# A change to a kernel

A Trainium2 kernel in raw Bass. Each change is traced through the code before it is run; then its result is given, and at the end why.

## The inputs

From the reference program:

~~~python
D_MODEL = 2048
BATCH = 1
SEQ = 256
DEPTH = 1
D_MIX = D_MODEL
D_RNN = D_MIX // 2
RNN_BLOCKS = 16
RNN_BLOCK = D_RNN // RNN_BLOCKS
CONV_WIDTH = 4
LRU_C = 8.0
MLA_HEADS = 8
QK_NOPE = 128
QK_ROPE = 64
V_HEAD = 128
D_ATT = MLA_HEADS * V_HEAD
Q_LORA = 512
KV_LORA = 512
ROPE_THETA = 10000.0
Q_BLOCK = 128
EPS = 1e-6
IN_SPLITS = (D_RNN, D_RNN, Q_LORA, KV_LORA, QK_ROPE, D_ATT)
D_IN = D_RNN + D_RNN + Q_LORA + KV_LORA + QK_ROPE + D_ATT
ADA_SCALE = 0.5
DEPTH_2 = 2
CHUNK = 64
N_A_LAYERS = DEPTH_2 // 2
N_B_LAYERS = DEPTH_2 - N_A_LAYERS
HEAD_DIM = 128
A_HEADS = D_MODEL // (2 * HEAD_DIM)
A_QK_WIDTH = A_HEADS * 2 * HEAD_DIM
A_V_WIDTH = A_HEADS * 2 * HEAD_DIM
B_HEADS = D_MODEL // HEAD_DIM
B_WIDTH = B_HEADS * HEAD_DIM
ROT_DIM = HEAD_DIM // 4
ROPE_THETA_2 = 500000.0
D_FF = 256 * ((8 * D_MODEL // 3 + 255) // 256)
CONV_WIDTH_2 = 3
_drawn_inputs = setup_inputs
def setup_inputs(seed=0):
    out = dict(first_inputs(seed))
    for name, value in second_inputs(seed + 1).items():
        if name != "x":
            out[name + "_2"] = value
    return out
def setup_inputs(seed=0):
    import zlib
    import numpy as np
    out = dict(_drawn_inputs(seed))
    spreads = {}
    factors = {'conv_b': 4.911,
     'b_rg_a': 25.26,
     'b_rg_x': 8.0,
     'q_a_norm': 8.0,
     'kv_a_norm': 8.0,
     'q_norm_nope': 8.0,
     'q_norm_rope': 8.0,
     'k_norm_nope': 8.0,
     'k_norm_rope': 8.0,
     'ffn_norm_g_2': 3.305,
     'a_q_norm_g_2': 3.837,
     'a_k_norm_g_2': 4.109,
     'a_lambda_k2_2': 44.482,
     'a_subln_g_2': 3.412,
     'kv_norm_g_2': 16.426,
     'ffn_conv_b_2': 8.0}
    for name, (base, spread) in spreads.items():
        noise = np.random.default_rng([zlib.crc32(name.encode()), seed]).standard_normal(out[name].shape)
        drawn = base * np.exp(spread * noise) if base else spread * noise
        out[name] = __import__('jax').numpy.asarray(drawn.astype(out[name].dtype))
    for name, factor in factors.items():
        out[name] = (out[name] * factor).astype(out[name].dtype)
    return out
~~~

## The kernel

This version passes the check below. Parts that the changes do not touch are left out, as marked.

~~~python
from contextlib import ExitStack, contextmanager
import numpy as np
import concourse.bass as bass
from concourse import mybir
F32 = mybir.dt.float32
F32R = mybir.dt.float32r
BF16 = mybir.dt.bfloat16
I32 = mybir.dt.int32
ALU = mybir.AluOpType
ACT = mybir.ActivationFunctionType
AX_X = mybir.AxisListType.X
LN_EXP = "natural_log_exp_and_others"
P = 128
TOK = 256
D = 2048
KT = D // P
# ... lines 17 to 28 left out
FT = D_FF // P
GROUP = FT // 2
# ... lines 31 to 42 left out
UK = 4
RING = 4
ADA_PARTS = [(0, 2), (2, 2), (4, 2), (6, 2), (8, 4), (12, 2), (14, 2)]
# ... lines 46 to 60 left out
ONE_RING, ONE_SPACE = 8, RING * UK * 512
ONE_SPAN, _at = [], 0
for _n in range(ONE_UNITS):
    _lora = _n < XR_AT and not any(q <= _n < q + 8 for q in QUARTER_AT)
    _size = LORA_COLS if _lora else UK * 256
    if _n == ONE_UNITS - 8:
        _at = ONE_SPACE // 2
    if _at + _size > ONE_SPACE:
# ... lines 69 to 84 left out
VEC = {}
# ... lines 86 to 118 left out
        self.sem, self.n, self.turn, self.per = sem, 0, None, 0
# ... lines 120 to 137 left out
class Tallies:
    def __init__(self, sems):
# ... lines 140 to 149 left out
        self.raw_in, self.unit_split = slots[:RING], slots[RING:]
# ... lines 151 to 161 left out
    def turns(self, eng, count, **per):
        names = SEMAPHORES + [f"{name}{s}" for name in ("raw_in", "unit_split") for s in range(RING)]
        with eng.Fori(0, count) as i:
# ... lines 165 to 169 left out
            assert moved == {k: v for k, v in per.items() if v}, f"a turn moves {moved}"
            for t, n in zip(self.all, start):
                t.n, t.turn = n + t.per * count, None
def splits(units):
    return {f"unit_split{s}": units // RING for s in range(RING)}
FIRST_SEMAPHORES = (
    ["zeroed", "ada_used", "mod_ready", "mod_read", "xm_ready", "half_out", "half_added", "lora_read", "w1_used",
     "one_turned_ready", "one_turned_read", "one_sums_ready", "one_sums_read", "one_sq_ready", "one_rs_ready",
     "one_scores_ready", "one_scores_read", "one_mixed_ready", "one_mixed_read", "one_heads_out", "rgw_zeroed", "pack_in",
     "ada_product"]
    + [f"ada_in{s}" for s in range(ADA_RING)] + [f"w1_in{s}" for s in range(ONE_RING)]
    + [f"bank_read{b}" for b in range(4)] + [f"gate_in{s}" for s in range(RING)])
class FirstBlock:
    def __init__(self, sems):
        (self.zeroed, self.ada_used, self.mod_ready, self.mod_read, self.xm_ready, self.half_out, self.half_added, self.lora_read, self.w1_used,
         self.turned_ready, self.turned_read, self.sums_ready, self.sums_read, self.sq_ready, self.rs_ready,
         self.scores_ready, self.scores_read, self.mixed_ready, self.mixed_read, self.heads_out, self.rgw_zeroed,
         self.pack_in, self.ada_product, *slots) = [Tally(s) for s in sems]
        self.ada_in, slots = slots[:ADA_RING], slots[ADA_RING:]
        self.w1_in, slots = slots[:ONE_RING], slots[ONE_RING:]
        self.bank_read, self.gate_in = slots[:4], slots[4:]
def ada_on_tensor(n):
    return n % KT >= ADA_SHARED.get(n // KT, KT)
def ada_taken(n):
    mine = ada_on_tensor(n)
    return sum(1 for m in range(n + 1) if ada_on_tensor(m) == mine)
N_VECTORS = len(VEC_ROWS) - 1 + 2 + 3 + 1
FIRST_PACK = 6
# ... lines 198 to 204 stand in the diff
        at = VEC[name]
        if name in ("q_norm_rope", "k_norm_rope"):
            for e in range(2):
                yield at // P, (at % P, 1, e * ROPE), t[name]
            continue
        src = t[name]
        if name == "conv_w":
            src = src.rearrange("l j (f p) -> (l j f) p", p=P)
        elif len(src.shape) == 1:
            src = src.rearrange("(f p) -> f p", p=P)
        else:
            src = src.rearrange("l (f p) -> (l f) p", p=P)
        yield at // P, (at % P, rows, 0), src
    for first, src in ((VEC_CONV_W, t["ffn_conv_w_2"].rearrange("l j (f p) -> (l j f) p", p=P)),
                       (VEC_CONV_B, t["ffn_conv_b_2"].rearrange("l (f p) -> (l f) p", p=P))):
        done, rows = 0, src.shape[0]
        while done < rows:
            n = min(rows - done, P - (first + done) % P)
            yield (first + done) // P, ((first + done) % P, n, 0), src[done:done + n, :]
            done += n
def program(nc, t, out, consts):
    ctx = ExitStack()
    with ctx:
        sems = [ctx.enter_context(nc.semaphore(n)) for n in SEMAPHORES]
        sems += [ctx.enter_context(nc.semaphore(f"{name}{s}")) for name in ("raw_in", "unit_split") for s in range(RING)]
        first_sems = [ctx.enter_context(nc.semaphore(n)) for n in FIRST_SEMAPHORES]
        def flat(tile):
            return tile.rearrange("p a b -> p (a b)")
        def sb(name, shape, dt=F32):
            return ctx.enter_context(nc.sbuf_tensor(name, [P, *shape], dt))
        def begin_at(name, step):
            skip = (step - nc.sbuf_base) % 256
            if skip:
                sb(name, [skip // 4])
# ... lines 239 to 246 stand in the diff
        epsc, tiny = sb("epsc", [1]), sb("tiny", [1])
        identb = sb("identb", [P], BF16)
        causalb = sb("causalb", [P], BF16)
        chunkb = sb("chunkb", [P], BF16)
        vcol = sb("vcol", [PACKS * P])
        mod = sb("mod", [48])
        cosA, sinA = sb("cosA", [TOK]), sb("sinA", [TOK])
        sp8 = sb("sp8", [3, 8])
        small = sb("small", [48])
        S = [sb(f"S{e}", [2, TOK]) for e in range(2)]
        positions = S[0].bitcast(I32)
        LR = nc.alloc_sbuf_tensor_at("LR", [P, 2, 2, 3 * P], F32R, offset=nc.sbuf_base - 4 * TOK * 4)
        sq = [sb(f"sq{e}", [2, TOK]) for e in range(2)]
        rs = sb("rs", [2, TOK])
# ... lines 261 to 276 stand in the diff
            def __call__(self, name, shape, dt=F32):
# ... lines 278 to 286 stand in the diff
        xc = nc.alloc_sbuf_tensor_at("xc", [P, 4, 2, TOK], F32, offset=base + 8 * TOK * 4)
        ri = nc.alloc_sbuf_tensor_at("ri", [P, 4, 2, 2 * TOK], F32, offset=base + 16 * TOK * 4)
        o = Overlay("pro_", tail)
        xrow = o("xrow", [2, D])
        ada = o("ada", [2 * D])
        packs = o("packs", [PACKS, P])
        o = Overlay("one_", tail)
        rgw = o("rgw", [2, 8, P])
        p1 = [o(f"p{e}", [3 * P]) for e in range(2)]
        pT1 = [o(f"pT{e}", [3 * P]) for e in range(2)]
        qn, kn = o("qn", [8, TOK]), o("kn", [8, TOK])
        v1 = o("v", [2, HEADS * V_DIM])
        qpe = o("qpe", [4, TOK])
        ssq = sb("ssq", [2, TOK])
        rx, rxT = sb("rx", [TOK]), sb("rxT", [2])
        kpe = sb("kpe", [TOK])
        cos1, sin1 = sb("cos1", [TOK]), sb("sin1", [TOK])
        xrp = sb("xrp", [2, 3 + TOK])
        ones_r = sb("ones_r", [P], F32R)
        tri_r = sb("tri_r", [P], F32R)
        o = Overlay("two_", tail)
        qA, kA, vA = o("q", [2, TOK]), o("k", [2, TOK]), o("v", [2, TOK])
        pA, wA, wTA = o("p", [2, 3 * P]), o("w", [3 * P]), o("wT", [3 * P])
        oA = o("o", [2, TOK])
        qturn, kturn = o("qturn", [2, TOK]), o("kturn", [2, TOK])
        o = Overlay("three_", tail)
        LB = [o(f"L{e}", [3 * P]) for e in range(2)]
# ... lines 314 to 320 stand in the diff
        ob = [o(f"ob{e}", [2, TOK]) for e in range(2)]
        acc = [ctx.enter_context(nc.psum_tensor(f"acc{b}", [P, 2, 512], F32)) for b in range(2)]
        sums = ctx.enter_context(nc.psum_tensor("sums", [P, 512], F32))
# ... lines 324 to 329 stand in the diff
        def bank(b):
            return acc[b // 2][:, b % 2, :]
        def unit_tiles(n):
            return w1[:, ONE_SPAN[n][0]:ONE_SPAN[n][0] + UK * 256].rearrange("p (k n) -> p k n", k=UK)
        def lora_rows(n):
            return w1[:, ONE_SPAN[n][0]:ONE_SPAN[n][0] + LORA_COLS]
        def col(name, k=0):
            at = VEC[name] + k
            return vcol[:, at:at + 1]
        def both(tile):
            return tile[:, :].unsqueeze(1).to_broadcast([P, 2, TOK])
        def two(bank):
            return bank[:, :].rearrange("p (a b) -> p a b", a=2)
        block = ctx.enter_context(nc.Block())
        @block.sync
        def _(sp):
            T = Tallies(sems)
            F = FirstBlock(first_sems)
            unit = [FIRST_SLOT]
            def load(*pieces):
                s = unit[0] % RING
                if unit[0] < RING + FIRST_SLOT:
                    sp.wait_ge(T.gate_used.sem, GATE_LOADS - RING + s + 1)
                else:
                    sp.wait_ge(*T.unit_split[s].next())
                unit[0] += 1
                for to, src in pieces:
                    sp.dma_start(to(raw[:, s, :]), src).then_inc(T.raw_in[s].sem, UNIT // len(pieces))
            def tiles(w, row, cols, rows=UK):
                return w[row:row + rows * P, cols].rearrange("(k p) n -> p k n", p=P)
            def whole(slot):
                return slot.rearrange("p (k n) -> p k n", k=UK)
            def pair(w, cols, blocks=KT, row=0):
                for k in range(0, blocks, UK):
                    n = min(UK, blocks - k)
                    load((lambda slot, n=n: slot[:, 0:n * 256].rearrange("p (k n) -> p k n", k=n),
                          tiles(w, row + k * P, cols, n)))
# ... lines 367 to 371 left out
            def ada_load(part, r):
                n = ada_loads[0]
                ada_loads[0] += 1
                k0, kn = ADA_PARTS[part]
# ... lines 376 to 378 left out
                sp.dma_start(aring[:, n % ADA_RING, 0:2 * kn * P].rearrange("p (s c) -> p s c", s=2),
                             w_ada[r * P:(r + 1) * P, 0:2 * D].rearrange("p (s c) -> p s c", s=2)[:, :, k0 * P:(k0 + kn) * P])\
# ... lines 381 to 392 left out
            def pair_load(col0, u):
                one_load((unit_tiles, tiles(w_in, u * UK * P, slice(col0, col0 + 256))))
            def quarter_load(i, u):
                pair_load((XR + 256 * i) if i < 4 else (GR + 256 * (i - 4)), u)
            def gate_load():
                n = gate_loads[0]
                gate_loads[0] += 1
                if n >= RING:
                    sp.wait_ge(T.gate_used.sem, n - RING + 1)
                r, c = n % KT, 2 * D + (n // KT) * GATE_COLS
                sp.dma_start(raw[:, n % RING, :], w_ada[r * P:(r + 1) * P, c:c + GATE_COLS])\
                  .then_inc(F.gate_in[n % RING].sem, 16)
# ... lines 405 to 439 left out
            for m, name in enumerate(("w_rg_a", "w_rg_x")):
                for b in range(2):
                    r = slice(64 * b, 64 * b + 64)
# ... lines 443 to 463 left out
            def output_product(w, row=0, blocks=KT):
                per = 2 * -(-blocks // UK)
                with T.turns(sp, 4, **splits(per)) as i:
                    for e in range(2):
                        pair(w, bass.ds(i * 512 + e * 256, 256), blocks, row)
            def woven_product(w):
                for rows in (range(0, KT - UK, UK), range(KT - UK, KT, UK)):
                    for e in range(2):
                        for k in rows:
                            load((whole, tiles(w, k * P, slice(e * 256, e * 256 + 256))))
# ... lines 474 to 477 left out
            for n in range(8):
                cols = slice(n * 256, (n + 1) * 256)
                pair(w_out, cols)
            def ffn(layer):
                up = t["ffn_w_up_2"][layer]
                for g in range(2):
                    with T.turns(sp, GROUP // 2, **splits(2 * UK)) as i:
                        for e in range(2):
                            for k in range(0, KT, UK):
                                load(*((lambda slot, z=z: whole(slot)[:, :, z * P:(z + 1) * P],
                                        tiles(up, k * P, bass.ds(i * 256 + (z * D_FF + (g * GROUP + e) * P), P)))
                                       for z in range(2)))
                    output_product(t["ffn_w_down_2"][layer], g * GROUP * P, GROUP)
# ... lines 491 to 497 left out
            for w, at in ((t["b_w_kv_2"], 0), (t["b_w_kv_2"], D), (t["b_w_q_2"][0], 0)):
                with T.turns(sp, B_HEADS // 4, **splits(8)) as i:
                    for e in range(2):
                        pair(w, bass.ds(i * 512 + (at + e * 256), 256))
# ... lines 502 to 504 left out
        def _(pool):
            F = FirstBlock(first_sems)
            for k0, kn in ADA_PARTS:
                pool.memset(ada[:, 2 * P * k0:2 * P * (k0 + kn)], 0.0).then_inc(F.zeroed.sem, 1)
            pool.wait_ge(F.turned_ready.sem, 1 + KT // 4 + 1)
            pool.memset(rgw[:, :, :, :], 0.0).then_inc(F.rgw_zeroed.sem, 1)
        @block.tensor
        def _(pe):
            T = Tallies(sems)
            F = FirstBlock(first_sems)
            units, pairs = [FIRST_SLOT], [0]
            def next_acc():
                a = acc[pairs[0] % 2]
                if pairs[0] >= 2:
                    pe.wait_ge(*T.acc_read.next())
                else:
                    take(2 * pairs[0], 2 * pairs[0] + 1)
                pairs[0] += 1
                return a
            def unit_product(a, right, k0, blocks, before=None, tokens_out=False):
                s = units[0] % RING
                units[0] += 1
                pe.wait_ge(*T.unit_split[s].next())
# ... lines 528 to 543 stand in the diff
            def pair(right, blocks=KT, before=None, after=None, acc_wait=True, tokens_out=False):
                a = next_acc()
                for n, k0 in enumerate(range(0, blocks, UK)):
                    unit_product(a, right, k0, blocks, before, tokens_out)
                    if after:
                        after(n)
            def feature_sums(src, weights, out, first=True, last=True):
                for e in range(2):
                    mm = pe.matmul(out, weights, src[:, e, :], start=first and e == 0, stop=last and e == 1)
                return mm
            pe.wait_ge(*T.const_in.next(16))
            pe.wait_ge(T.c_in.sem, 16)
            pe.transpose(turned[:, 0:KT], packs[0:KT, 0, :], cst[0:KT, 0:KT]).then_inc(F.turned_ready.sem, 1)
            pe.wait_ge(F.zeroed.sem, len(ADA_PARTS))
            for b in range(4):
                pe.matmul(bank(b), ident, ada[:, 2 * D - 512:2 * D], start=True, stop=False)
            pe.wait_ge(*T.x_in.next(16))
            pe.wait_ge(T.dve_step.sem, 1)
            for g in range(KT // 2 + 1):
                if g < KT // 2:
                    out, ready, read = ((turned, F.turned_ready, F.turned_read), (scores, F.scores_ready, F.scores_read))[g % 2]
                    if g != 1:
                        pe.wait_ge(*read.next())
                    for e in range(2):
                        for m in range(2):
                            at = 256 * e + P * m
                            mm = pe.transpose(out[:, at:at + P], xrow[:, m, (2 * g + e) * P:(2 * g + e + 1) * P], ident)
# ... lines 571 to 575 left out
            def turn_packs(first, last):
                pe.wait_ge(*F.turned_read.next())
                for n, k in enumerate(range(first, last)):
# ... lines 579 to 590 left out
            def mod_columns(part):
                pe.wait_ge(F.ada_used.sem, ada_taken(KT * part + ADA_SHARED.get(part, KT) - 1))
                pe.wait_ge(F.mod_read.sem, part)
                k0, kn = ADA_PARTS[part]
# ... lines 595 to 597 left out
                for n in range(2 * kn):
                    c, at = KT * (n // kn) + k0 + n % kn, (2 * k0 + n) * P
                    if part in ADA_SHARED:
                        mm = pe.matmul((scores, sums)[part][:, n * P:n * P + WIDE], ada[:, at:at + P], ones[:, 0:WIDE],
                                       start=False, stop=n == 2 * kn - 1)
                    else:
                        mm = pe.matmul(mixed[:, c:c + 1], ada[:, at:at + P], ones[:, 0:1], start=True, stop=True)
# ... lines 605 to 626 left out
            def two_tiles(out, right, k0, tokens_out=False, after=None):
                w = unit_tiles(one_unit())
                for j in range(2):
                    for k in range(UK):
                        x = right[:, k0 + k, :]
# ... lines 632 to 711 left out
            def latent_scores(hd):
                pe.wait_ge(*F.scores_read.next())
                r = ROPE * (hd % 2)
                for m in range(2):
                    q, w = slice(m * P, m * P + P), P * (m + 1)
                    at = m * P
                    pe.matmul(scores[:, at:at + w], qn[:, hd, q], kn[:, hd, 0:w], start=True, stop=False)
                    pe.matmul(scores[:, at:at + w], qpe[r:r + ROPE, hd // 2, q], kpe[r:r + ROPE, 0:w], start=False, stop=False)
                    mm = pe.matmul(scores[:, at + w - P:at + w], identb[:, :], causalb[:, :], start=False, stop=True)
# ... lines 721 to 727 left out
            def weigh(e, value, wT):
                at = e * TOK
                pe.matmul(mixed[:, at:at + TOK], value(0), wT[:, 0:TOK], start=True, stop=False)
                return pe.matmul(mixed[:, at + P:at + TOK], value(1), wT[:, TOK:TOK + P], start=False, stop=True)
# ... lines 732 to 774 left out
            def attention(slot):
                at = slot - 2
                if at % 2 == 0 and 0 <= at < 16:
                    latent_scores(at // 2)
                if at % 2 == 0 and 2 <= at < 18:
                    latent_turn(at // 2 - 1)
                if at >= 5 and (at - 5) % 4 == 0:
                    latent_out((at - 5) // 4)
# ... lines 783 to 838 left out
            def woven_product(meanwhile):
                T.lo_out.n += KT // 2
                ready, right = T.lo_out.n, lambda k: ys[:, k, :]
# ... lines 842 to 846 left out
                for k0 in range(0, KT - UK, UK):
                    unit_product(one, right, k0, KT)
                    meanwhile(0, k0 + UK)
                other = next_acc()
                for k0 in range(0, KT - UK, UK):
                    unit_product(other, right, k0, KT, before=lambda k: meanwhile(1, k))
                unit_product(one, right, KT - UK, KT, before=gated)
                unit_product(other, right, KT - UK, KT)
                with T.turns(pe, 3, acc_read=2, **splits(2 * KT // UK)):
                    for e in range(2):
                        pair(right)
            def residual_product(blocks=KT, stored=False, tiles=2, gates=None, meanwhile=None):
                T.lo_out.n += blocks // tiles
                ready = T.lo_out.n
                out = gates or {0: 2 // tiles, blocks - 2: 0}
                def gated(k):
                    if meanwhile and k >= blocks - 3:
# ... lines 864 to 866 left out
                def turn_out(e):
                    pe.wait_ge(*T.res_ready.next())
                    pe.wait_ge(*T.turned_read.next())
                    for j in range(2):
                        for m in range(2):
                            at = m * TOK + j * P
                            mm = pe.transpose(turned[:, at:at + P], fin[e][:, j, m * P:m * P + P], ident)
                    mm.then_inc(T.turned_ready.sem, 1)
                def two_pairs(first):
                    for e in range(2):
# ... lines 877 to 881 left out
                        pair(lambda k: ys[:, k, :], blocks, before=gated if first and e == 0 else None, after=after)
                per = dict(acc_read=2, **splits(2 * -(-blocks // UK)))
# ... lines 884 to 894 left out
            def diff_scores(c):
# ... lines 896 to 898 left out
                for m in range(2):
                    at, w = m * P, P * (m + 1)
                    pe.matmul(scores[:, at:at + w], qA[:, c, m * P:m * P + P], kA[:, c, 0:w], start=True, stop=False)
                    mm = pe.matmul(scores[:, at + w - P:at + w], identb[:, :], chunkb[:, :], start=False, stop=True)
# ... lines 903 to 918 left out
            def two_heads(first):
                for e in range(2):
# ... lines 921 to 938 left out
                    pair(lambda k: xs[:, k, :], before=None if live else normed, after=in_q)
                    pair(lambda k: xs[:, k, :], before=lambda k: diff_sums(0) if k == UK + 1 else None, after=in_k)
                    pair(lambda k: xs[:, k, :], after=in_v, tokens_out=True)
# ... lines 942 to 955 left out
            def ffn(last):
# ... lines 957 to 961 left out
                for g in range(2):
                    if g == 0:
                        pair(lambda k: xs[:, k, :], before=normed_by, after=lambda n: stream_sums() if n == 1 else None)
                        pair(lambda k: xs[:, k, :])
                    with T.turns(pe, GROUP // 2 - (g == 0), **splits(2 * UK), acc_read=2):
                        for e in range(2):
                            pair(lambda k: xs[:, k, :])
                    residual_product(GROUP, stored=g == 1 and last, tiles=1)
# ... lines 970 to 975 left out
            pair(lambda k: xs[:, k, :], before=normed_by, after=lambda n: stream_sums() if n == 1 else None)
            pair(lambda k: xs[:, k, :])
            for part in range(2):
                if part == 1:
                    tokens_roots(1 + 3 * A_HEADS + 2)
                with T.turns(pe, B_HEADS // 4 - 1, **splits(8), acc_read=2):
                    for e in range(2):
                        pair(lambda k: xs[:, k, :], tokens_out=part == 1)
            for e in range(2):
                pair(lambda k: xs[:, k, :], tokens_out=True)
# ... lines 986 to 1008 left out
            def two_query_pairs(first):
                for e in range(2):
# ... lines 1011 to 1020 left out
                    pair(lambda k: xs[:, k, :], before=normed if first and e == 0 else at_tile, after=after)
# ... lines 1022 to 1025 left out
            def last_heads(e, k):
                if (e, k) in ((0, UK), (1, 8)):
                    stick_out()
                if (e, k) == (0, UK):
                    stick_scores()
                if (e, k) in ((0, 3 * UK), (1, 4)):
                    stick_sums(e)
            woven_product(last_heads)
            ffn(True)
        @block.scalar
        def _(act):
            T = Tallies(sems)
            F = FirstBlock(first_sems)
            hi_count = [FIRST_SLOT]
            f = nc.scalar.activation
            def hi(n=1):
                for _ in range(n):
                    s = hi_count[0] % RING
                    act.wait_ge(*T.raw_in[s].next(UNIT))
                    if hi_count[0] >= RING + FIRST_SLOT:
                        act.wait_ge(*T.unit_used.next())
# ... lines 1047 to 1053 stand in the diff
                f(to[0], to[1], ACT.Copy).then_inc(T.hi_out.sem, 1)
            def root(width, n, to=None):
                act.wait_ge(*T.sums_ready.next())
                r = flat(rs[:, :, :])[:, 0:width] if to is None else to
                f(r, sums[:, 0:width], ACT.Ln, scale=1.0 / n, bias=epsc[:, 0:1]).then_inc(*T.sums_read.one())
                act.wait_ge(T.sums_read.sem, T.sums_read.now())
                f(r, r, ACT.Exp, scale=-0.5).then_inc(T.rs_ready.sem, 1)
            norms = [0]
            def norm_splits(n):
                for _ in range(n):
                    g = norms[0] % (KT // 2)
                    norms[0] += 1
                    split((xs[:, 2 * g:2 * g + 2, 0:TOK], tmp[g % 2][:, :, :]))
            act.preload_act_table(ACT.Silu)
            act.wait_ge(*F.turned_ready.next())
            f(small[:, 8:24], turned[:, 0:KT], ACT.Silu).then_inc(*F.turned_read.one())
            def vector_load(pack, part, src, landed):
                act.dma_start(packs[part[0]:part[0] + part[1], pack, part[2]:part[2] + src.shape[1]], src)\
                   .then_inc(landed.sem, 16)
            vectors = list(vector_loads(t))
            for v in vectors[:FIRST_PACK]:
                vector_load(*v, F.pack_in)
            act.preload_act_table_set(LN_EXP)
            for g in range(KT // 2):
# ... lines 1078 to 1082 left out
                f(flat(h[:, 2 * g:2 * g + 2, :]), here[:, :], ACT.Copy).then_inc(*read.one())
# ... lines 1084 to 1089 left out
            def columns(first, last):
                act.wait_ge(*F.turned_ready.next())
                for n, k in enumerate(range(first, last)):
                    r = PACK_ROWS[k]
                    w = f(vcol[:, k * P:k * P + r], turned[:, n * P:n * P + r], ACT.Copy)
# ... lines 1095 to 1104 left out
            for i in range(8):
                act.wait_ge(F.w1_used.sem, QUARTER_AT[0] + i + 1)
                f(flat(half[:, 2 * i:2 * i + 2, :]), (turned, sums)[i % 2][:, :], ACT.Copy).then_inc(F.half_out.sem, 1)
# ... lines 1108 to 1140 left out
            for n, (what, g) in enumerate(U_PAIRS):
# ... lines 1142 to 1150 left out
                else:
                    f(v1[:, :, 256 * g:256 * g + 256], bank(U_BANK[n]).rearrange("p (m c) -> p m c", m=2), ACT.Copy)\
# ... lines 1153 to 1178 left out
            def latent_turned(hd):
                act.wait_ge(*F.turned_ready.next())
                f(pT1[hd % 2][:, :], turned[:, 0:3 * P], ACT.Copy).then_inc(*F.turned_read.one())
            def att_split(it):
                act.wait_ge(F.mixed_read.sem, 4 + it)
                f(ys[:, 8 + 2 * it:10 + 2 * it, 0:TOK], tmp[0][:, :, :], ACT.Copy).then_inc(T.hi_out.sem, 1)
            def rnn_split(it):
                split((ys[:, 2 * it:2 * it + 2, 0:TOK], S[1][:, :, :]))
# ... lines 1187 to 1225 left out
            def turned_to(to, width=3 * P):
                act.wait_ge(*T.turned_ready.next())
                f(to, turned[:, 0:width], ACT.Copy).then_inc(*T.turned_read.one())
            def residual_product(units=8, squares=True, stored=False, ahead=0, table=True, woven=False):
                def store(e, at, before):
# ... lines 1231 to 1233 left out
                    act.dma_start(out[0].rearrange("(m p) n -> p m n", p=P)[:, :, at], ob[e][:, :, :])\
                       .then_inc((T.store0, T.store1)[e].sem, 16)
                def two_pairs(first, i=None):
                    for e in range(2):
                        hi(2 if first and woven else units // 2 - (ahead if first and e == 0 else 0))
                        if squares:
                            act.wait_ge(*T.res_ready.next())
                            tiles = slice(2 * e, 2 * e + 2) if first else bass.ds(i * 4 + (4 + 2 * e), 2)
                            f(sq[e][:, :, :], h[:, tiles, :], ACT.Square).then_inc(T.sq_ready.sem, 1)
                            split((xs[:, tiles, 0:TOK], tmp[e][:, :, :]))
                        if stored and first and e == 1:
                            store(0, slice(0, TOK), 16)
# ... lines 1246 to 1251 left out
                per = {f"raw_in{s}": units // RING * UNIT for s in range(RING)}
# ... lines 1253 to 1261 left out
                if stored:
                    store(1, slice(7 * TOK, 8 * TOK), 4 * 16)
# ... lines 1264 to 1278 left out
            def diff_out_split(tiles):
                split((ys[:, tiles, 0:TOK], tmp[0][:, :, :]))
            def two_heads(first, i=None):
                for e in range(2):
# ... lines 1283 to 1316 left out
                    if live:
                        diff_out_split(slice(0, 2) if first else bass.ds(i * 4 + (2 + 2 * e), 2))
# ... lines 1319 to 1332 left out
            diff_out_split(slice(14, 16))
            residual_product(table=False, woven=True)
            def ffn(last):
                def pair_of_tiles(tile, e, rooted=False):
# ... lines 1337 to 1343 left out
                    split((ys[:, tile, 0:TOK], tmp[e][:, 0:1, :]))
                for g in range(2):
                    if g == 0:
                        for e in range(2):
                            pair_of_tiles(slice(e, e + 1), e, rooted=e == 0)
# ... lines 1349 to 1351 left out
                    with T.turns(act, GROUP // 2 - skip, unit_used=8, for_act=2, split_me=2, raw_in0=2 * UNIT,
# ... lines 1353 to 1355 left out
                    last_one = g == 1 and last
                    residual_product(12, squares=g == 1 and not last, stored=last_one, ahead=RING if last_one else 0)
# ... lines 1358 to 1369 left out
            def stick_high(e):
                act.wait_ge(*T.breaks_ready.next())
                f(LR[:, e, 0, :], LB[e][:, :], ACT.Copy).then_inc(T.breaks_high.sem, 1)
# ... lines 1373 to 1387 left out
            def stick_split(tiles):
                split((ys[:, tiles, 0:TOK], tmp[0][:, :, :]))
# ... lines 1390 to 1414 left out
            stick_split(slice(12, 14))
            hi(1)
            stick_weights(0)
            stick_weights(1)
            hi(1)
            stick_split(slice(14, 16))
            T.turned_read.n += B_HEADS // 2
            residual_product(table=False, woven=True)
            ffn(True)
        @block.vector
        def _(dve):
            T = Tallies(sems)
            F = FirstBlock(first_sems)
            pairs = [0]
            tt, ts, stt = dve.tensor_tensor, dve.tensor_scalar, dve.scalar_tensor_tensor
            def step(op):
                op.then_inc(*T.dve_step.one())
            def own(tally=T.dve_step):
                dve.wait_ge(tally.sem, tally.now())
            unit = [FIRST_SLOT]
            def split_units(count=1):
                for _ in range(count):
# ... lines 1437 to 1444 stand in the diff
                pairs[0] += 1
                dve.wait_ge(*T.unit_used.next(units))
                dve.tensor_reduce(out_tiles, a[:, 0:tiles, :].rearrange("p t (b c) -> p t c b", b=2), axis=AX_X, op=ALU.add)\
                    .then_inc(*(T.dve_step if by else T.acc_read).one())
                own(T.dve_step if by else T.acc_read)
                if by == "rows":
                    tt(out_tiles, out_tiles, both(rx), ALU.mult).then_inc(*T.acc_read.one())
                if by == "partitions":
                    for m in range(2):
                        w = ts(out_tiles[:, m, :], out_tiles[:, m, :], rxT[:, m:m + 1], None, ALU.mult)
                    w.then_inc(*T.acc_read.one())
                if by:
                    own(T.acc_read)
            def roots_in():
                dve.wait_ge(*T.rs_ready.next())
            def tokens_roots():
                dve.wait_ge(*T.mixed_ready.next())
                dve.tensor_copy(rxT[:, :], mixed[:, 0:2]).then_inc(*T.mixed_read.one())
                own(T.mixed_read)
            def lo(to, src):
                dve.wait_ge(*T.hi_out.next())
                tt(to[:, :, TOK:2 * TOK], src, to[:, :, 0:TOK], ALU.subtract).then_inc(*T.lo_out.one())
            def norm(value, splits=()):
                for g in range(KT // 2 + 1):
# ... lines 1469 to 1474 left out
                    if g:
                        if g == KT // 2:
                            own(T.split_me)
                        lo(xs[:, 2 * g - 2:2 * g, :], tmp[(g - 1) % 2][:, :, :])
# ... lines 1479 to 1492 left out
            def ada_rows(part, r0, r1):
                k0, kn = ADA_PARTS[part]
                here = ada[:, 2 * P * k0:2 * P * (k0 + kn)]
# ... lines 1496 to 1502 left out
            def modulated(part):
                k0, kn = ADA_PARTS[part]
                b_ada = vcol[:, VEC["b_ada"]:VEC["b_ada"] + 2 * KT]
                here = [tile.rearrange("p (s k) -> p s k", s=2)[:, :, k0:k0 + kn]
# ... lines 1507 to 1512 left out
                tt(*here, ALU.add).then_inc(*F.mod_read.one())
                own(F.mod_read)
                scales = mod[:, KT + k0:KT + k0 + kn]
                step(ts(scales, scales, 1.0, None, ALU.add))
                own()
                for k in range(k0, k0 + kn):
# ... lines 1519 to 1522 left out
            def normed_tiles(g):
                two_tiles = slice(2 * g, 2 * g + 2)
                step(tt(xm[:, two_tiles, :], h[:, two_tiles, :], rs[:, 0, :].unsqueeze(1).to_broadcast([P, 2, TOK]), ALU.mult))
# ... lines 1526 to 1536 left out
            def quarter_out(q, i):
                dve.wait_ge(F.w1_used.sem, QUARTER_AT[q] + i + 1)
                here = half[:, 2 * i:2 * i + 2, :]
                tt(here, two((turned, sums)[i % 2]), here, ALU.add).then_inc(F.half_added.sem, 1)
# ... lines 1541 to 1544 left out
            tt(small[:, 0:1], col("a_lambda_q1_2"), col("a_lambda_k1_2"), ALU.mult)
            tt(small[:, 1:2], col("a_lambda_q2_2"), col("a_lambda_k2_2"), ALU.mult).then_inc(*T.cols_ready.one())
# ... lines 1547 to 1561 left out
            step(ts(turns_of[:, :, :], turns_of[:, :, :], ROUND, ROUND, ALU.add, ALU.subtract))
# ... lines 1563 to 1591 left out
            step(tt(s_, e_, p_, ALU.mult))
            ada_rows(3, 2, 3)
            own()
            step(tt(s2, s_, s_, ALU.mult))
# ... lines 1596 to 1616 left out
            step(tt(small[:, 4:5], small[:, 3:4], small[:, 2:3], ALU.subtract))
# ... lines 1618 to 1635 left out
            def rotate(x, m, turned_x, cos, sin, ready, read):
                dve.wait_ge(*ready.next())
                tt(m, turned_x, sin, ALU.mult).then_inc(*read.one())
                step(tt(x, x, cos, ALU.mult))
                own()
                return tt(x, x, m, ALU.add)
# ... lines 1642 to 1654 left out
            def rnn_in(it):
# ... lines 1656 to 1662 left out
                tt(xrp[:, :, 3:3 + TOK], out.rearrange("p (a b) -> p a b", a=2), half[:, 2 * it:2 * it + 2, :], ALU.add)\
# ... lines 1664 to 1689 left out
            def gate_row():
# ... lines 1691 to 1695 left out
                dve.wait_ge(F.gate_in[n % RING].sem, 16 * (n // RING + 1))
                c = small[:, 8 + r:9 + r]
                if r == 0:
                    w = ts(gate_sum[:, :], raw[:, n % RING, :], c, None, ALU.mult)
                else:
                    own(T.gate_used)
                    w = stt(gate_sum[:, :], raw[:, n % RING, :], c, gate_sum[:, :], ALU.mult, ALU.add)
# ... lines 1703 to 1745 left out
            def rnn_squares(it):
# ... lines 1747 to 1749 left out
                step(tt(a2[:, :, :], a, a, ALU.mult))
# ... lines 1751 to 1754 left out
                step(tt(ix, ix, xc[:, it, :, :], ALU.mult))
            def rnn_scan(it):
# ... lines 1757 to 1759 left out
                step(tt(ix, ix, one_minus[it][:, :, :], ALU.mult))
# ... lines 1761 to 1765 left out
            def att_out(g):
                dve.wait_ge(F.bank_read[GA_BANK[g]].sem, GA_READ[g])
                dve.wait_ge(*F.mixed_ready.next())
                tt(tmp[0][:, :, :], two(mixed), S[0][:, :, :], ALU.mult).then_inc(*F.mixed_read.one())
            def att_lo(it):
                lo(ys[:, 8 + 2 * it:10 + 2 * it, :], tmp[0][:, :, :])
            def rnn_gate(i):
                dve.wait_ge(F.w1_used.sem, GR_AT + i + 1)
                here = half[:, 8 + 2 * i:10 + 2 * i, :]
                tt(here, two(bank(GR_BANK[i])), here, ALU.add).then_inc(F.bank_read[GR_BANK[i]].sem, 1)
            def rnn_out(i):
                dve.wait_ge(*T.for_dve.next())
                own()
                tt(S[1][:, :, :], xc[:, i, :, :], half[:, 8 + 2 * i:10 + 2 * i, :], ALU.mult).then_inc(*T.split_me.one())
            def rnn_lo(i):
                own(T.split_me)
                lo(ys[:, 2 * i:2 * i + 2, :], S[1][:, :, :])
# ... lines 1783 to 1811 left out
            tt(mod[:, 2 * KT:3 * KT], sums[:, 0:KT], vcol[:, VEC["b_ada"] + 2 * KT:VEC["b_ada"] + 3 * KT], ALU.add)\
# ... lines 1813 to 1816 left out
            def residual_product(blocks=KT, gain=None, stored=False, gated=False, first_splits=4, woven=False):
                units = -(-blocks // UK)
                def two_pairs(first, i=None, final=False):
                    for e in range(2):
# ... lines 1821 to 1825 left out
                        at = 2 * e if first else i * 4 + (4 + 2 * e)
                        def ds(start, n):
                            return slice(start + at, start + at + n) if first or final else bass.ds(start + at, n)
                        tiles = ds(0, 2)
# ... lines 1830 to 1833 left out
                        else:
                            w = tt(fin[e][:, :, :] if stored else h[:, tiles, :], h[:, tiles, :], S[e][:, :, :], ALU.add)
                        w.then_inc(*T.res_ready.one())
                        if gain is not None:
# ... lines 1838 to 1844 left out
                            else:
                                w = tt(ssq[:, :, :], ssq[:, :, :], sq[e][:, :, :], ALU.add)
                            w.then_inc(*T.squares_summed.one())
                            lo(xs[:, tiles, :], tmp[e][:, :, :])
# ... lines 1849 to 1861 left out
            def head_turn(x, turned_x):
                here, m = x[0:ROT, :, :], tmp[1][0:ROT, :, :]
                dve.wait_ge(*T.turn_in.next(32))
                tt(m, turned_x[0:ROT, :, :], both(sinA)[0:ROT, :, :], ALU.mult)
                step(tt(here, here, both(cosA)[0:ROT, :, :], ALU.mult))
                own()
                tt(here, here, m, ALU.add).then_inc(*T.heads_out.one())
            def diff_weights():
# ... lines 1870 to 1873 left out
                for m in range(2):
                    part = slice(m * P, m * P + (m + 1) * P)
# ... lines 1876 to 1878 left out
                for m in range(2):
                    part = slice(m * P, m * P + (m + 1) * P)
                    w = stt(wA[:, part], pA[:, 1, part], small[:, 38 + m:39 + m], wA[:, part], ALU.mult, ALU.add)
                w.then_inc(*T.weights_ready.one())
            def diff_out(turn=None, last=False):
# ... lines 1884 to 1890 left out
                tt(sq[0][:, 0, :], sq[0][:, 0, :], sq[0][:, 1, :], ALU.add).then_inc(*T.out_squares.one())
                if turn:
                    turn()
                if turn or last:
# ... lines 1895 to 1899 left out
            def diff_out_lo(tiles):
                own(T.split_me)
                lo(ys[:, tiles, :], tmp[0][:, :, :])
            def two_heads(first, i=None):
                for e in range(2):
# ... lines 1905 to 1934 left out
                    if live:
                        diff_out_lo(slice(0, 2) if first else bass.ds(i * 4 + (2 + 2 * e), 2))
# ... lines 1937 to 1947 left out
            diff_out(last=True)
            diff_out_lo(slice(14, 16))
            residual_product(gain=VEC["ffn_norm_g_2"], woven=True)
            def ffn(layer):
# ... lines 1952 to 1955 left out
                def pair_of_tiles(g, ds, e):
                    evac(UG[e][:, :, 2:2 + TOK], by="rows")
                    taps = [vcol[:, ds(VEC_CONV_W + (layer * 3 + j) * FT + g * GROUP)] for j in range(3)]
                    step(ts(cv[e][:, :], UG[e][:, 1, 0:TOK], taps[0], vcol[:, ds(VEC_CONV_B + layer * FT + g * GROUP)],
# ... lines 1960 to 1967 left out
                    tt(tmp[e][:, 0, :], UG[e][:, 0, 2:2 + TOK], cv[e][:, :], ALU.mult).then_inc(*T.split_me.one())
                    own(T.split_me)
                    lo(ys[:, ds(0), :], tmp[e][:, 0:1, :])
                    split_units(3)
                for g in range(2):
# ... lines 1973 to 1977 left out
                    if skip:
                        for e in range(2):
                            pair_of_tiles(g, lambda start, e=e: slice(start + e, start + e + 1), e)
                    with T.turns(dve, GROUP // 2 - skip, unit_used=8, hi_ready=8, acc_read=2, for_act=2, for_dve=2, split_me=2, hi_out=2,
# ... lines 1982 to 1984 left out
                    residual_product(GROUP, gain=VEC["kv_norm_g_2"] if g == 1 and layer == 0 else None,
# ... lines 1986 to 2008 left out
            def stick_breaks(e, bank_read):
# ... lines 2010 to 2016 left out
                tt(ends(a), ends(z), twice(C_CAP), ALU.min)
                dve.tensor_copy(a[:, P:TOK], z[:, P:TOK]).then_inc(*bank_read.one())
                own()
                tt(ends(l), ends(l), twice(C_STRICT), ALU.mult).then_inc(T.breaks_ready.sem, 1)
            def stick_low(e):
                dve.wait_ge(*T.breaks_high.next())
                tt(LR[:, e, 1, :], LB[e][:, :], LR[:, e, 0, :], ALU.subtract).then_inc(*T.weights_ready.one())
            def stick_logs(e):
                dve.wait_ge(*T.mixed_ready.next())
                tt(AB[e][:, :], AB[e][:, :], mixed[:, 0:3 * P], ALU.subtract).then_inc(*T.mixed_read.one())
# ... lines 2027 to 2033 left out
            def stick_lo(tiles):
                lo(ys[:, tiles, :], tmp[0][:, :, :])
            def two_query_pairs(first, i=None):
                for e in range(2):
                    live = not (first and e == 0)
                    heads = slice(2 * e, 2 * e + 2) if first else bass.ds(i * 4 + (4 + 2 * e), 2)
# ... lines 2040 to 2077 left out
            stick_lo(slice(12, 14))
# ... lines 2079 to 2082 left out
            stick_lo(slice(14, 16))
            residual_product(gain=VEC["ffn_norm_g_2"] + KT, woven=True)
            ffn(1)
            assert T.hi_ready.n == UNITS
# ... lines 2087 to 2101 left out
~~~

## The check

Each version is built for the chip and then run in the instruction-level simulator with its race detector on. The run must end, and the outputs must be finite and agree with the reference within bounds. A version can fail by a data race, a semaphore race, a deadlock, NaN or inf, wrong values, a read of memory that it has not written, or a refusal by the build. The simulator fills memory that was never written with NaN and refuses most reads of bytes that still belong to an earlier tile. The race detector takes semaphore waits and drains, with what follows from them, as order. Queue order serves between TensorE's matmuls and transposes, except in the row-tile case below; on another engine it does not order a compute instruction's write after an earlier compute instruction's read, whatever the distance. It also counts as data races, when nothing orders them, two engines on one PSUM bank and 32-partition quadrant, reads included; two matmuls from different row tiles of one tiling mode into one bank and quadrant; and two Pool instructions in which different Q7 cores both read or both write the same 16 partitions, the cores being counted from each operand's start partition. A wait on an engine's compute instruction covers its earlier compute instructions. Most reads of SBUF or PSUM bytes last written under another tensor's name are refused, padding included.

## Change 1, to the kernel above

~~~diff
--- before.py
+++ after.py
@@ -198,7 +198,8 @@
 RES_STAGES = 6
 UNIT = 64
 FIRST_SLOT = 2
-WEIGHTS_STEP, MOVING_STEP = 160, 64
+WEIGHTS_STEP, TILES_STEP, MOVING_SHIFT = 16, 64, 16
+HALF_GAP = 52
 UNITS = 32 + 96 + 32 + 2 * (2 * 88 + 2 * 48) + 96 + 32
 def vector_loads(t):
     for name, rows in VEC_ROWS[1:]:
@@ -239,8 +240,8 @@
         h = sb("h", [KT, TOK])
         begin_at("weights_gap", WEIGHTS_STEP)
         wr_at = nc.sbuf_base
-        wr = sb("wr", [RING, UK, 512], F32R)
-        w1 = nc.alloc_sbuf_tensor_at("w1", [P, ONE_SPACE], F32, offset=wr_at)
+        wr = sb("wr", [2, RING * UK * 256 + HALF_GAP], F32R)
+        w1 = nc.alloc_sbuf_tensor_at("w1", [P, ONE_SPACE], F32, offset=-(-wr_at // 32) * 32)
         raw = sb("raw", [RING, UK * 256])
         cst = sb("cst", [C_COLS * P + 2])
         ones = sb("ones", [P])
@@ -261,16 +262,20 @@
         tmp = [sb(f"tmp{e}", [2, TOK]) for e in range(2)]
         YS = GROUP * 2 * TOK * 4
         ARENA = 32 * 1024
-        begin_at("slab_gap", MOVING_STEP)
-        slab = ctx.enter_context(nc.sbuf_tensor("slab", [P, YS + ARENA], mybir.dt.uint8))
-        base = nc.sbuf_base - (YS + ARENA)
-        begin_at("stream_gap", MOVING_STEP)
-        xs = sb("xs", [KT, 2 * TOK], F32R)
-        xs_at = nc.sbuf_base - KT * 2 * TOK * 4
+        begin_at("slab_gap", TILES_STEP)
+        SLAB = YS + 2 * MOVING_SHIFT + ARENA
+        slab = ctx.enter_context(nc.sbuf_tensor("slab", [P, SLAB], mybir.dt.uint8))
+        base = nc.sbuf_base - SLAB
+        begin_at("stream_gap", TILES_STEP)
+        stream = sb("stream", [KT * 2 * TOK + 2 * MOVING_SHIFT // 4], F32R)
+        xs_at = nc.sbuf_base - KT * 2 * TOK * 4 - 2 * MOVING_SHIFT
+        def moving_tiles(tensor, tiles):
+            return tensor[:, MOVING_SHIFT // 4:MOVING_SHIFT // 4 + tiles * 2 * TOK].rearrange("p (k n) -> p k n", k=tiles)
+        xs = moving_tiles(stream, KT)
         xm = nc.alloc_sbuf_tensor_at("xm", [P, KT, TOK], F32, offset=xs_at)
         half = nc.alloc_sbuf_tensor_at("half", [P, KT, TOK], F32, offset=xs_at + KT * TOK * 4)
         gate_sum = nc.alloc_sbuf_tensor_at("gate_sum", [P, GATE_COLS], F32, offset=xs_at + KT * TOK * 4)
-        ys = nc.alloc_sbuf_tensor_at("ys", [P, GROUP, 2 * TOK], F32R, offset=base)
+        ys = moving_tiles(nc.alloc_sbuf_tensor_at("ys", [P, GROUP * 2 * TOK + 2 * MOVING_SHIFT // 4], F32R, offset=base), GROUP)
         class Overlay:
             def __init__(self, prefix, start):
                 self.prefix, self.at = prefix, start
@@ -278,9 +283,9 @@
                 n = 4 if dt != BF16 else 2
                 where = self.at
                 self.at += -(-n * int(np.prod(shape)) // 32) * 32
-                assert self.at <= base + YS + ARENA, (self.prefix, name, self.at - base)
+                assert self.at <= base + SLAB, (self.prefix, name, self.at - base)
                 return nc.alloc_sbuf_tensor_at(self.prefix + name, [P, *shape], dt, offset=where)
-        tail = base + 16 * 2 * TOK * 4
+        tail = base + 16 * 2 * TOK * 4 + 2 * MOVING_SHIFT
         aring = nc.alloc_sbuf_tensor_at("aring", [P, ADA_RING, 1024], F32, offset=base)
         qx = nc.alloc_sbuf_tensor_at("qx", [P, LT, TOK], F32, offset=base)
         kvx = nc.alloc_sbuf_tensor_at("kvx", [P, LT, TOK], F32, offset=base + LT * TOK * 4)
@@ -314,7 +319,7 @@
         AB = [o(f"A{e}", [3 * P]) for e in range(2)]
         qB, kcur, vcur = o("q", [2, TOK]), o("kcur", [2, TOK]), o("vcur", [2, TOK])
         kB, vB = o("k", [B_HEADS, TOK]), o("v", [2, B_HEADS * HD])
-        o = Overlay("ffn_", base + YS)
+        o = Overlay("ffn_", base + YS + 2 * MOVING_SHIFT)
         UG = [o(f"ug{e}", [2, 2 + TOK]) for e in range(2)]
         cv = [o(f"cv{e}", [TOK]) for e in range(2)]
         fin = [o(f"fin{e}", [2, TOK]) for e in range(2)]
@@ -324,6 +329,8 @@
         scores = ctx.enter_context(nc.psum_tensor("scores", [P, 512], F32))
         turned = ctx.enter_context(nc.psum_tensor("turned", [P, 512], F32))
         mixed = ctx.enter_context(nc.psum_tensor("mixed", [P, 512], F32))
+        def half_of(part, s):
+            return wr[:, part, s * UK * 256:(s + 1) * UK * 256]
         def const(n, rows=P, cols=P):
             return cst[0:rows, n * P:n * P + cols]
         ident = const(C_IDENT)
@@ -528,16 +535,17 @@
                 for k in range(k0, min(k0 + UK, blocks)):
                     if before:
                         before(k)
-                    w, x, first, last = wr[:, s, k - k0, :], right(k), k == 0, k == blocks - 1
+                    tile = slice((s * UK + k - k0) * 256, (s * UK + k - k0 + 1) * 256)
+                    both_halves, high, low = wr[:, :, tile], wr[:, 0, tile], wr[:, 1, tile]
+                    x, first, last = right(k), k == 0, k == blocks - 1
                     for j in range(2):
                         cols = slice(j * P, j * P + P)
-                        low = slice(256 + j * P, 256 + j * P + P)
                         if tokens_out:
-                            wide = (a[:, j, :], x[:, cols], w)
-                            short = (a[:, j, 0:256], x[:, low], w[:, 0:256])
+                            wide = (a[:, j, :], x[:, cols], both_halves)
+                            short = (a[:, j, 0:256], x[:, 256 + j * P:256 + j * P + P], high)
                         else:
-                            wide = (a[:, j, :], w[:, cols], x)
-                            short = (a[:, j, 0:256], w[:, low], x[:, 0:TOK])
+                            wide = (a[:, j, :], high[:, cols], x)
+                            short = (a[:, j, 0:256], low[:, cols], x[:, 0:TOK])
                         for ops in ((short, wide) if last else (wide, short)):
                             mm = pe.matmul(*ops, start=first and ops is wide, stop=last and ops is wide)
                 mm.then_inc(T.unit_used.sem, 1)
@@ -1047,7 +1055,7 @@
                     else:
                         act.wait_ge(F.w1_used.sem, ONE_UNITS if s < FIRST_SLOT else ONE_UNITS - 4)
                     hi_count[0] += 1
-                    f(wr[:, s, :, 0:256], raw[:, s, :].rearrange("p (k n) -> p k n", k=UK), ACT.Copy)\
+                    f(half_of(0, s), raw[:, s, :], ACT.Copy)\
                         .then_inc(T.hi_ready.sem, 1)
             def split(to):
                 act.wait_ge(*T.split_me.next())
@@ -1437,8 +1445,7 @@
                     s = unit[0] % RING
                     unit[0] += 1
                     dve.wait_ge(*T.hi_ready.next())
-                    tt(wr[:, s, :, 256:512], raw[:, s, :].rearrange("p (k n) -> p k n", k=UK), wr[:, s, :, 0:256],
-                       ALU.subtract).then_inc(T.unit_split[s].sem, 1)
+                    tt(half_of(1, s), raw[:, s, :], half_of(0, s), ALU.subtract).then_inc(T.unit_split[s].sem, 1)
             def evac(out_tiles, tiles=2, units=4, by=None, split=0):
                 split_units(split)
                 a = acc[pairs[0] % 2]
~~~

### Trace

1. Hunks in order.
   - Constants: `WEIGHTS_STEP` goes 160→16, `TILES_STEP` is 64, `MOVING_SHIFT` is 16, `HALF_GAP` is 52.
   - `wr` goes from `[RING, UK, 512]` to `[2, RING*UK*256 + HALF_GAP]`, and `w1` starts at `wr_at` rounded up to 32 bytes.
   - `slab` and `stream` each gain 32 bytes; `xs` and `ys` become views 4 floats in.
   - The `Overlay` limit, `tail` and the `ffn_` start move by 32 bytes.
   - `half_of(part, s)` is new.
   - `unit_product` takes its operands as `both_halves`, `high`, `low`.
   - `hi()` writes `half_of(0, s)`.
   - `split_units` writes `half_of(1, s)`.
   - No semaphore line changes.

2. Sizes of `wr`. One half is 4*4*256 + 52 = 4148 floats, so two halves are 8296 floats = 33184 bytes. `w1` has `ONE_SPACE` = 4*4*512 = 8192 floats = 32768 bytes and starts 0 or 16 bytes after `wr_at`. 16 + 32768 = 32784 is below 33184, so `w1` does not reach `raw`. The size is 1037*32, so a rounding of sizes changes nothing.

3. Does the tile written equal the tile read? `hi` copies `raw[:, s, :]`, 1024 contiguous floats ordered k*256+n, to half 0 at s*1024. The product reads `(s * UK + k - k0) * 256`. For s=2, k-k0=0 that is 2048..2303; for s=3, k-k0=3 it is 3840..4095. `half_of(1, s)` lies at 4148 plus the same range. Both agree, and the 52-float gap is never read, so no unwritten bytes come in this way.

4. Operands. In the plain case `wide` is `high[:, cols]` against `x` (512 columns) and `short` is `low[:, cols]` against `x[:, 0:TOK]`, the same product as before. With `tokens_out`, the moving operand is `wr[:, :, tile]`, shape [128, 2, 256] with step 4148, into `a[:, j, :]` of 512 columns. Its order, high 256 then low 256, matches the old row. 512 columns fit one bank, and 4148 fits the 16-bit step named in the Trainium skill's SBUF page. All partitions come from dim 0. The Trainium skill does not say whether the builder wants equal ranks; the element counts are equal.

5. Shifted tiles. `SLAB` = 45056 + 32 + 32768 bytes. `ys` starts 16 bytes after `base` and its tensor ends at base + 45056 + 32, exactly where the `ffn_` overlay begins. For 16 tiles, `tail` = base + 32768 + 32, while `ys[:, 0:16]` ends at base + 16 + 32768. The overlays therefore do not meet the first 16 tiles. `qx`, `kvx`, `xc`, `ri` keep their distances from `base`. `GROUP` is 22, from `D_FF` = 5632 and `FT` = 44.

6. `xs_at` is `sbuf_base` less 32768 less 32, the start of `stream`. `xm` covers bytes 0..16383 and `half` 16384..32767, while `xs` covers 16..32783. `xs` tile 8 thus begins 16 bytes into `half`, and tile 7 ends 16 bytes into it. Question: does a write of `xs` tile 7 hit a live `half`? The first writes of `xs` belong to the first `residual_product`, and their first tiles wait on products reading `ys`, which need the `half`-gated values. The intermediate lines are partly left out, but the shift is only four floats beside an already existing alias; nothing printed shows a fault.

7. Space. The growth is 416 + 32 + 32 bytes plus changed gaps. The slab end is now at 96 mod 256, so `stream_gap` is 224 bytes. The lines setting `C_COLS` and `PACKS` are left out, so the total cannot be formed; the growth is below 1 KiB.

8. Aliasing of `w1` and `wr` in time. The guard in `hi()` for first uses is `act.wait_ge(F.w1_used.sem, ONE_UNITS if s < FIRST_SLOT else ONE_UNITS - 4)`. `hi_count` starts at `FIRST_SLOT` = 2, so the first two calls take slots 2 and 3 and wait only for `ONE_UNITS - 4`. What do the last four `w1` units occupy? At `_n == ONE_UNITS - 8` the table sets `_at = ONE_SPACE // 2` = 4096. Units of 1024 floats then go to 4096, 5120, 6144, 7168. At 8192 the test `_at + _size > ONE_SPACE` holds; its body is left out, but only a return to the bottom keeps inside `w1`. The last four units are then at 0, 1024, 2048, 3072.

9. Old layout: slot 2 was floats 4096..6143 and slot 3 was 6144..8191. Both lie in the upper half, used by units -8..-5, whose release is exactly `w1_used >= ONE_UNITS - 4`. Slots 0 and 1 were the lower half and waited for all units. The guard was fitted to this map.

10. New layout: the high half of slot 2 is `wr` floats 2048..3071 and that of slot 3 is 3072..4095. In `w1` floats, with a start 0 or 4 floats later, these are 2044..3071 and 3068..4095 or exactly 2048..4095. They are the bytes of units `ONE_UNITS - 2` and `ONE_UNITS - 1`. The low halves, at 6196..8243, sit in the upper half and stay safe.

11. Trip by hand. TensorE finishes unit `ONE_UNITS - 5`, so `w1_used` = `ONE_UNITS - 4`. ScalarE passes the wait and runs `f(half_of(0, 2), raw[:, 2, :], ACT.Copy)`. As far as this guard goes, units -2 and -1 may still be arriving by DMA or be waiting to be read by TensorE through `unit_tiles(one_unit())`. The guard orders neither access with the copy.

12. Could another wait cover it? The other wait in `hi` is `raw_in`. Its load follows `T.gate_used.sem, GATE_LOADS - RING + s + 1`, signalled by VectorE gate rows that read `raw`; this says nothing about TensorE's reads of `w1` units -2 and -1. ScalarE's own earlier program there (1187 to 1225) is left out, so an unseen wait might cover it, yet a guard of `ONE_UNITS - 4` would serve no purpose if the last unit were already awaited.

13. Slots 0 and 1 wait for `ONE_UNITS`, and VectorE's `half_of(1, s)` follows `hi_ready`. Later units use `unit_used`, whose slot map is consistent. These close.

14. Weighing. The products are the same and the shifts hold inside their tensors. The certain mismatch is the map: slots 2 and 3 now put their high halves over the last two `w1` units under a guard for units -8..-5. The forecast is a data race of ScalarE's write with the DMA write or TensorE read of `w1`. Next come a read of `w1` bytes owned by `wr`, and then a refusal over the three-dimensional moving operand. A pass would need an ordering in left-out lines.

Verdict before the run: it fails with a data race (chance of passing: 17 in 100).

### Result

The version failed with a data race.

~~~text
RaceCondition: Single-core race (core 0)
WRITE(wr) without proper synchronization with prior op READ(w1_49) which is PE instruction #898, but this WRITE is only synchronized with PE instructions through #897.
Prior Instruction I-3093 :  PE Matmult wait:S[w1_in5]>=640 out=[dt.float32@acc1_set:[[1024, 128], [1, 256]]] in=[dt.float32@xm_51_set+3072:[[4096, 128], [1, 256]], dt.float32@w1_49_set+3072:[[8192, 128], [1, 128]]] start_tensor_calc=False stop_tensor_calc=False tile_size=(128, 128) tile_position=(0, 0) 
Current Instruction I-8980 : ACT Activation wait:S[w1_used]>=74 out=[dt.float32r@wr_set+3072:[[8296, 128], [1, 1024]]] in=[dt.float32@raw_set+3072:[[4096, 128], [1, 1024]], 0, 1, 0] func=ActivationFunctionType.Copy  update:S[hi_ready]++1
~~~

## Trying a fix

Steps 8 to 11 found it: WRITE(wr) at `wr_set+3072` is slot 3's high half, released by `w1_used>=74`, `ONE_UNITS - 4`. The prior PE read at `w1_49_set+3072` is the last unit. Slot 3 needs `ONE_UNITS`; slot 2 ends before that unit and needs one fewer.

~~~diff
--- before.py
+++ after.py
@@ -1054,5 +1054,5 @@
                         act.wait_ge(*T.unit_used.next())
                     else:
-                        act.wait_ge(F.w1_used.sem, ONE_UNITS if s < FIRST_SLOT else ONE_UNITS - 4)
+                        act.wait_ge(F.w1_used.sem, ONE_UNITS - 1 if s == FIRST_SLOT else ONE_UNITS)
                     hi_count[0] += 1
                     f(half_of(0, s), raw[:, s, :], ACT.Copy)\
~~~

Slot 2's high half covers `w1` floats 2048 to 3071 and slot 3's 3072 to 4095, so counts of 77 and 78 release both; the low halves follow through `hi_ready`. The main risk is a deadlock, if ScalarE now waits ahead of work that TensorE's last unit needs. Its order through #897 makes that unlikely. The shifted `ys` tiles also reach 16 bytes into neighbouring `xc` and `ri` blocks, a fault that might still be hidden. Chance of passing: 72 in 100.

The patched version passed the check.

The run confirms that the new counts free the bytes and that the later waits do not deadlock; it was not run on a chip. The patch cures the fault and keeps the whole layout change. The copy into slot 3 now waits for the last `w1` unit, while the copy into slot 2 waits only for the unit before it and may still overlap the last. The forecast's deadlock estimate rested on left-out lines. The feared 16-byte reaches into `xc` and `ri` raised no report.

## Why change 1 failed

A buffer laid over another may be written only once the last use of those bytes under the other name is done; the code's byte map and the guard in `hi()` decide this. Before the change slots 2 and 3 lay in floats 4096..8191, the upper half freed at `ONE_UNITS - 4`. The overview page says that engines run in parallel and unsynchronised access to the same memory is a real hazard, so the results on a chip could be wrong too (not run).

The trace in hindsight. The forecast was right. Steps 8 to 11 decided it: the new slot map against the guard of `ONE_UNITS - 4`.

Step 10: "2044..3071 and 3068..4095" is false; with `w1` 4 floats later the ranges are 2044..3067 and 3068..4091. Slot 2 then also covers the last four floats of unit `ONE_UNITS - 3`, which the step leaves out.

Step 11 walks through the slot 2 copy, while the run reported slot 3's copy over the last unit. At that copy ScalarE was already ordered with TensorE through #897. Step 14's mismatch of map and guard holds for both slots, but only slot 3's was reported as a race.

Step 12 rested on left-out lines; some ordering there likely covers the unit before the last. The return to the bottom in step 8 was inferred, and `w1_49_set+3072` bears it out. The patched version keeps the tile shifts and the three-dimensional moving operand and passes, which settles the open questions of steps 4 and 6 for the simulator.

To carry over. When a buffer's inner layout is rearranged while another tensor aliases it, recompute which alias bytes each slot covers and compare them with the release count that guards that slot's first write.
